# A change to a kernel

A Trainium2 kernel in Tile. Each change is traced through the code before it is run; then its result is given, and at the end why.

## The reference

~~~python
import numpy as np
def setup_inputs():
    batch, m, k, n = 16, 512, 512, 512
    return {
        "a": np.random.randn(batch, k, m).astype(np.float32),
        "b": np.random.randn(batch, n, k).astype(np.float32),
    }
def reference(a: np.ndarray, b: np.ndarray) -> np.ndarray:
    return np.matmul(a.transpose(0, 2, 1), b.transpose(0, 2, 1)).astype(np.float32)
import numpy as _np_drawn
_drawn = setup_inputs
def setup_inputs():
    _np_drawn.random.seed(27415084)
    return _drawn()
~~~

## The kernel

This version passes the check below.

~~~python
from contextlib import ExitStack
import concourse.bass as bass
import concourse.tile as tile
from concourse import bass_utils, mybir
from concourse.masks import make_identity
from concourse._compat import with_exitstack
@with_exitstack
def kernel_body(
    ctx: ExitStack,
    tc: tile.TileContext,
    a: bass.AP,
    b: bass.AP,
    out: bass.AP,
):
    nc = tc.nc
    P = 128
    B, K, M = a.shape
    _, N, _ = b.shape
    KO = K // P
    KJ = KO // 2
    MO = M // P
    NR = 2 * N // P
    assert B % 2 == 0 and B > 8
    f32 = mybir.dt.float32
    cdt = mybir.dt.bfloat16
    a_v = a.rearrange("b (ki ko) m -> b ki ko m", ko=KO)
    b_v = b.rearrange("(p g) (ni r) k -> p (g ni) r k", g=2, r=NR)
    out_v = out.rearrange("b (mi mo) n -> b mi mo n", mo=MO)
    LOADS = 4
    PAIRS = 3
    OUTS = 5
    LAG = 3
    TAIL = 3
    H = B // 2
    STORED = H - (H - OUTS) + 1
    stored = tc.alloc_semaphore("stored")
    all_stored = nc.sync.alloc_register("all_stored")
    with tc.tile_critical():
        sb = lambda name, shape, dt: ctx.enter_context(nc.sbuf_tensor(name, shape, dt))
        ps = lambda name, shape, dt: ctx.enter_context(nc.psum_tensor(name, shape, dt))
        sem = tc.alloc_semaphore
        a_sb = [sb(f"a_sb{s}", [P, KO, M], f32) for s in range(LOADS)]
        b_sb = [sb(f"b_sb{s}", [P, NR, K], f32) for s in range(PAIRS)]
        o_sb = [sb(f"o_sb{s}", [P, 2, MO, N], f32) for s in range(OUTS)]
        a_bf = [sb(f"a_bf{s}", [P, KO, M], cdt) for s in range(2)]
        b_bf = sb("b_bf", [P, NR, K], cdt)
        bt_sb = [sb(f"bt_sb{s}", [P, KJ, N], f32) for s in range(2)]
        identity = sb("identity", [P, P], f32)
        bt_ps = ps("bt_ps", [P, KJ, NR, P], f32)
        o_ps = [ps(f"o_ps{s}", [P, MO // 2, N], f32) for s in range(2)]
        a_in = [sem(f"a_in{s}") for s in range(LOADS)]
        b_in = [sem(f"b_in{s}") for s in range(PAIRS)]
        o_out = [sem(f"o_out{s}") for s in range(OUTS)]
        turned = sem("turned")
        summed = sem("summed")
        last_go = sem("last_go")
        id_go = sem("id_go")
        bc_go = sem("bc_go")
        bt_go = sem("bt_go")
        ac_go = sem("ac_go")
        od_go = sem("od_go")
        oa_go = sem("oa_go")
        def store(eng, j, part=slice(0, 2)):
            eng.dma_start(
                out_v[2 * j + part.start:2 * j + part.stop].rearrange("b p mo n -> p b mo n"),
                o_sb[j % OUTS][:, part],
            ).then_inc(o_out[j % OUTS] if j + OUTS < H else stored, 16)
        def run_sp(sp):
            for i in range(B):
                for p in ([0] if i == 0 else [(i + 1) // 2] if i % 2 and i + 1 < B else []):
                    if p >= PAIRS:
                        sp.wait_ge(turned, p - PAIRS + 1)
                    sp.dma_start(b_sb[p % PAIRS][:], b_v[p]).then_inc(b_in[p % PAIRS], 16)
                s, use = i % LOADS, i // LOADS
                if use:
                    sp.wait_ge(summed, MO * (i - LOADS) + 1)
                if i % 2 == 0 and i // 2 >= OUTS:
                    sp.wait_ge(o_out[i // 2 % OUTS], 16 * (i // 2 // OUTS))
                sp.dma_start(a_sb[s][:], a_v[i]).then_inc(a_in[s], 16)
            for j in range(H - TAIL, H - 1):
                sp.wait_ge(summed, MO * (2 * j + 2) + 3)
                store(sp, j)
            sp.wait_ge(summed, MO * (B - 1) + 3)
            store(sp, H - 1, slice(0, 1))
            sp.wait_ge(last_go, 3)
            store(sp, H - 1, slice(1, 2))
            sp.reg_mov(all_stored, 16 * STORED)
        def run_pool(pool):
            pool.sem_inc(od_go, 1)
            pool.sem_inc(oa_go, 1)
            pool.memset(identity[:], 0.0).then_inc(id_go, 1)
            pool.wait_ge(id_go, 1)
            pool.affine_select(
                out=identity[:],
                in_=identity[:],
                compare_op=mybir.AluOpType.not_equal,
                fill=1.0,
                base=0,
                pattern=[[-1, P]],
                channel_multiplier=1,
            ).then_inc(id_go, 1)
        def cast_a(act, i):
            s = i % LOADS
            act.wait_ge(a_in[s], 16 * (i // LOADS + 1))
            act.copy(a_bf[i % 2][:], a_sb[s][:]).then_inc(ac_go, 1)
        def copy_out(eng, i, rm, go):
            q = rm if isinstance(rm, int) else rm.stop - 1
            eng.wait_ge(summed, MO * i + q + 1)
            copy = eng.copy if eng is nc.scalar else eng.tensor_copy
            h = q // 2
            p = rm - 2 * h if isinstance(rm, int) else slice(None)
            copy(o_sb[i // 2 % OUTS][:, i % 2, rm, :], o_ps[h][:, p, :]).then_inc(go, 1)
        def run_dve(dve):
            def cast_b(p, h):
                n = 3 if h and p + 1 == H else 1
                r = slice(h * NR // 2, (h + 1) * NR // 2)
                dve.wait_ge(b_in[p % PAIRS], 16 * (p // PAIRS + 1))
                dve.tensor_copy(b_bf[:, r, :], b_sb[p % PAIRS][:, r, :]).then_inc(bc_go, n)
            def turn(p, g):
                if g == 0:
                    dve.wait_ge(turned, p + 1)
                dve.tensor_copy(
                    bt_sb[g][:].rearrange("p j (ni r) -> p j ni r", r=NR),
                    bt_ps[:].rearrange("p j r (g ni) -> p g j ni r", g=2)[:, g],
                ).then_inc(bt_go, 1)
            cast_b(0, 0)
            cast_b(0, 1)
            turn(0, 0)
            for p in range(H):
                if p + 1 < H:
                    cast_b(p + 1, 0)
                copy_out(dve, 2 * p, slice(0, 2), od_go)
                turn(p, 1)
                if p + 1 < H:
                    cast_b(p + 1, 1)
                    copy_out(dve, 2 * p + 1, slice(0, 2), od_go)
                    turn(p + 1, 0)
            copy_out(dve, B - 1, slice(0, 2), last_go)
        def run_act(act):
            cast_a(act, 0)
            for i in range(B - 1):
                cast_a(act, i + 1)
                copy_out(act, i, slice(2, 4), oa_go)
                j, odd = divmod(i - LAG, 2)
                if odd and 0 <= j < H - TAIL:
                    store(act, j)
            copy_out(act, B - 1, 2, last_go)
            copy_out(act, B - 1, 3, last_go)
        def run_pe(pe):
            def take(s, n=1):
                pe.wait_ge(s, n).then_inc(s, -n)
            def turn(h):
                take(bc_go)
                w = b_bf[:].bitcast(f32).rearrange("p r (pk j) -> p r j pk", j=KJ)
                for j in range(KJ):
                    for r in range(h * NR // 2, (h + 1) * NR // 2):
                        last = pe.transpose(bt_ps[:, j, r, :], w[:, r, j, :], identity[:])
                if h:
                    last.then_inc(turned, 1)
            def half(x, h):
                a_r = a_bf[x][:].rearrange("p rk (pm rm) -> p rk rm pm", rm=MO)
                bt_h = bt_sb[x][:].bitcast(cdt).rearrange("p j (n h) -> p j h n", h=2)
                if h == 0:
                    if x == 0:
                        take(bt_go)
                    take(ac_go)
                take((od_go, oa_go)[h])
                for q in range(2):
                    for rk in range(KO):
                        last = pe.matmul(
                            o_ps[h][:, q, :],
                            a_r[:, rk, 2 * h + q, :],
                            bt_h[:, rk // 2, rk % 2, :],
                            start=(rk == 0),
                            stop=(rk == KO - 1),
                        )
                    last.then_inc(summed, 1)
            pe.wait_ge(id_go, 2)
            turn(0)
            turn(1)
            with pe.Fori(0, H) as _i:
                half(0, 0)
                half(0, 1)
                take(bt_go)
                turn(0)
                half(1, 0)
                turn(1)
                half(1, 1)
        run_sp(nc.sync)
        run_pool(nc.gpsimd)
        run_dve(nc.vector)
        run_act(nc.scalar)
        run_pe(nc.tensor)
    nc.sync.wait_ge(stored, nc.sync.snap(all_stored))
_INS = ['a', 'b']
_OUTS = [((16, 512, 512), 'float32')]
def kernel(**inputs):
    import numpy as _np
    import concourse.bacc as _bacc
    import concourse.tile as _tile
    from concourse import mybir as _mybir
    from concourse.bass_utils import run_bass_kernel_spmd as _run
    nc = _bacc.Bacc("TRN2", target_bir_lowering=False, num_devices=1)
    arrays, args = {}, []
    for name in _INS:
        a = _np.ascontiguousarray(inputs[name])
        if a.dtype.kind in "iu":
            a = a.astype(_np.int64)
        arrays[f"in_{name}_dram"] = a
        args.append(nc.dram_tensor(f"in_{name}_dram", a.shape, _mybir.dt.from_np(a.dtype), kind="ExternalInput").ap())
    for i, (shape, dtype) in enumerate(_OUTS):
        dt = _mybir.dt.from_np(_np.dtype(dtype))
        args.append(nc.dram_tensor(f"out_{i}_dram", shape, dt, kind="ExternalOutput").ap())
    with _tile.TileContext(nc) as tc:
        kernel_body(tc, *args)
    r = _run(nc, [arrays], core_ids=[0])
    got = tuple(r.results[0][f"out_{i}_dram"] for i in range(len(_OUTS)))
    return got[0]
~~~

## The check

Each version is built for the chip and then run in the instruction-level simulator with its race detector on. The run must end, and the outputs must be finite and agree with the reference within bounds. A version can fail by a data race, a semaphore race, a deadlock, NaN or inf, wrong values, a read of memory that it has not written, or a refusal by the build. The simulator fills memory that was never written with NaN and refuses most reads of bytes that still belong to an earlier tile. Tile gives a tile its slot at its first write; tiles of one tag take their slots in the order in which the code first writes them, while other ready work may be reordered; a deadlock over slots is found when the kernel is built.

## Change 1, to the kernel above

~~~diff
--- before.py
+++ after.py
@@ -32,7 +32,7 @@
     LAG = 3
     TAIL = 3
     H = B // 2
-    STORED = H - (H - OUTS) + 1
+    STORED = H - (H - OUTS) + 2
     stored = tc.alloc_semaphore("stored")
     all_stored = nc.sync.alloc_register("all_stored")
     with tc.tile_critical():
@@ -60,17 +60,20 @@
         ac_go = sem("ac_go")
         od_go = sem("od_go")
         oa_go = sem("oa_go")
-        def store(eng, j, part=slice(0, 2)):
+        def store(eng, j, part=slice(0, 2), mo=slice(0, MO)):
             eng.dma_start(
-                out_v[2 * j + part.start:2 * j + part.stop].rearrange("b p mo n -> p b mo n"),
-                o_sb[j % OUTS][:, part],
+                out_v[2 * j + part.start:2 * j + part.stop, :, mo].rearrange("b p mo n -> p b mo n"),
+                o_sb[j % OUTS][:, part, mo],
             ).then_inc(o_out[j % OUTS] if j + OUTS < H else stored, 16)
         def run_sp(sp):
             for i in range(B):
                 for p in ([0] if i == 0 else [(i + 1) // 2] if i % 2 and i + 1 < B else []):
                     if p >= PAIRS:
                         sp.wait_ge(turned, p - PAIRS + 1)
-                    sp.dma_start(b_sb[p % PAIRS][:], b_v[p]).then_inc(b_in[p % PAIRS], 16)
+                    for r in (slice(0, 1), slice(1, NR)) if p == 0 else (slice(0, NR),):
+                        sp.dma_start(
+                            b_sb[p % PAIRS][:, r, :], b_v[p][:, r, :]
+                        ).then_inc(b_in[p % PAIRS], 16)
                 s, use = i % LOADS, i // LOADS
                 if use:
                     sp.wait_ge(summed, MO * (i - LOADS) + 1)
@@ -82,8 +85,10 @@
                 store(sp, j)
             sp.wait_ge(summed, MO * (B - 1) + 3)
             store(sp, H - 1, slice(0, 1))
+            sp.wait_ge(last_go, 2)
+            store(sp, H - 1, slice(1, 2), slice(0, MO - 1))
             sp.wait_ge(last_go, 3)
-            store(sp, H - 1, slice(1, 2))
+            store(sp, H - 1, slice(1, 2), slice(MO - 1, MO))
             sp.reg_mov(all_stored, 16 * STORED)
         def run_pool(pool):
             pool.sem_inc(od_go, 1)
@@ -114,7 +119,7 @@
             def cast_b(p, h):
                 n = 3 if h and p + 1 == H else 1
                 r = slice(h * NR // 2, (h + 1) * NR // 2)
-                dve.wait_ge(b_in[p % PAIRS], 16 * (p // PAIRS + 1))
+                dve.wait_ge(b_in[p % PAIRS], 16 * (p // PAIRS + (2 if p % PAIRS == 0 else 1)))
                 dve.tensor_copy(b_bf[:, r, :], b_sb[p % PAIRS][:, r, :]).then_inc(bc_go, n)
             def turn(p, g):
                 if g == 0:
~~~

### Trace

1. The diff, hunk by hunk.
 - `STORED` gets `+ 2` in place of `+ 1`: the final count waited for on `stored`.
 - `store` gains `mo`: it slices the third dim of `out_v` and of `o_sb[j % OUTS]`.
 - `run_sp` loads `b_v[p]` for p == 0 as two DMAs, rows r 0:1 and 1:NR, each adding 16 to `b_in[0]`.
 - The tail of `run_sp` adds `sp.wait_ge(last_go, 2)` and a store of batch 15, mo 0:3. The store after `last_go` 3 shrinks to mo 3:4.
 - `cast_b` waits for `16 * (p // PAIRS + (2 if p % PAIRS == 0 else 1))`.

2. Constants: B = 16, H = 8, P = 128, KO = 4, MO = 4, NR = 8, OUTS = 5, PAIRS = 3, TAIL = 3.
 STORED = 8 - 3 + 2 = 7. A store increments `stored` when j + 5 >= 8, so j = 3 to 7. In `run_act`, `odd and 0 <= j < H - TAIL` issues j = 0 to 4, so j = 3 and 4 give two. In `run_sp`, `range(5, 7)` gives j = 5 and 6. Then j = 7 is stored as batch 14 whole, batch 15 mo 0:3 and batch 15 mo 3:4, which is three. The total is 7 DMAs and 112 counts, and `reg_mov(all_stored, 16 * STORED)` holds 112. The final wait asks for every increment and is reachable.

3. Is the new slicing legal and complete? `out_v` is [16, 128, 4, 512]. `out_v[15:16, :, 0:3]` is [1, 128, 3, 512], rearranged to [128, 1, 3, 512]. `o_sb[2][:, 1:2, 0:3]` is [128, 1, 3, 512] too. The second piece is [128, 1, 1, 512] on both sides. Partition is dim 0 of the SBUF operand and the last dim is contiguous. Together they cover mo 0:4 of batch 15 once, with no overlap in DRAM. Default calls pass `slice(0, 4)`, the full range.

4. The split load. `b_sb[0][:, 0:1, :]` and `b_sb[0][:, 1:8, :]` are disjoint, and `b_v[0]` is [128, 8, 512], sliced alike. Could a wait pass with only one landed? The two DMAs can complete in either order, and the Trainium skill's page on DMA: Bandwidth & Descriptors warns that two DMAs in flight on one semaphore can fill each other's count. The only waiters on `b_in[0]` are in `cast_b`. For p = 0 the threshold is 16 * (0 + 2) = 32, the sum of both full increments, so partial counts cannot meet it.
 For p = 3 the threshold is 48: 32 from p = 0 plus 16. For p = 6 it is 64: 48 plus 16. The other slots are unchanged: p = 1, 2 wait for 16, p = 4, 5 for 32, and p = 7 (slot 1) for 48. Slot 1 receives p = 1, 4, 7, which makes 48.

5. Is the p = 3 load into slot 0 still safe? It sits behind `sp.wait_ge(turned, 1)`. The `turned` increment comes from PE's `turn(1)` after both `take(bc_go)`, which follow both casts of p = 0, which followed `b_in[0]` at 32. Both halves of the first load have landed and been read before the reload. p = 6 waits for `turned` 4, after the casts of p = 3. This holds.

6. The store of batch 14. `sp.wait_ge(summed, 4 * 15 + 3)` waits for 63. PE increments `summed` once per q, so 63 is the first group of `half(1, 1)` for i = 15. Before it PE ran `take(od_go)` in `half(1, 0)` and `take(oa_go)` in `half(1, 1)`. Does this cover the copies of i = 14? `od_go` starts at 1 from Pool, and each half consumes one token and frees one by the copy. The token taken for i = 15 is the one the copy of i = 14 gave. Both copies of batch 14 are therefore complete. This line is untouched and closes.

7. The new wait, `sp.wait_ge(last_go, 2)`. The following store reads `o_sb[2][:, 1:2, 0:3]`. Its writers are:
 - `copy_out(dve, B - 1, slice(0, 2), last_go)`: rows 0 and 1, increment 1, from VectorE.
 - `copy_out(act, B - 1, 2, last_go)`: row 2, increment 1, from ScalarE.
 The third increment is `copy_out(act, B - 1, 3, last_go)`: row 3, also ScalarE.
 Which pairs of increments make 2? Either {DVE, ACT row 2} or {ACT row 2, ACT row 3}. ScalarE's queue is strict FIFO, so row 2 precedes row 3, and row 2 is therefore always in the pair. Nothing so far puts DVE's increment in it.

8. Does something else order DVE's copy before ACT's row 3 copy or before the SP store? DVE waits for `summed` >= 4 * 15 + 1 + 1 = 62. ACT row 2 waits for 63 and row 3 for 64. These thresholds order the starts only against PE, which never waits for DVE's copy of i = 15: its last `take(od_go)` consumed the token of i = 14. There is no later `take` after `half(1, 1)` of the last trip, and no PE step between 62 and 64 depends on this copy. SP's earlier wait on `summed` 63 likewise proves only that DVE was permitted to start. DVE and ACT are independent processors, so the pair {ACT row 2, ACT row 3} is permitted by the semaphores.

9. What happens on the likely timing? DVE moves 1024 fp32 per partition out of PSUM at 1x: (120 + 1024) / 0.96 is about 1.2 us from 62. ACT row 2 starts about four N = 512 matmuls later, near 0.9 us, and takes (172 + 512) / 1.2, about 0.6 us. Row 3 starts near 1.7 us and ends near 2.3 us. DVE would normally finish before row 3, so the values would come out right. The order is by timing, not by a semaphore: the count of 2 cannot tell DVE's increment from the second of ACT's.

10. Did the version before have this ambiguity? Its only wait on `last_go` was for 3, the sum of all increments, where every one is required. The retained wait for 3 is still exact. The new wait at a partial sum with two unordered incrementing engines is the difference. The other multi-writer semaphores are clear: `od_go` gets Pool's token first, and DVE's first increment follows `summed` 2, which follows PE's `take` of that token. `stored` and `b_in[0]` are waited for only at full sums of what was issued.

11. Deadlock: `last_go` reaches 2 and then 3 without SP, and `stored` reaches 112, so nothing hangs. SBUF and PSUM sizes are unchanged.

12. Weighing. The load split, the store count and the shapes close. The fault is `sp.wait_ge(last_go, 2)`, met by different sets of increments from VectorE and ScalarE. It is a semaphore ambiguity first; the unordered read of rows 0 and 1 against DVE's write is its consequence, so a report as a data race is the second possibility. Wrong values are unlikely on the simulated timing. The forecast is a semaphore race reported on `last_go`.

Verdict before the run: it fails with a semaphore race (chance of passing: 6 in 100).

### Result

The version failed with a semaphore race.

~~~text
SemaphoreRace: Activation (I-278) increments semaphore 115:last_go from 2 to 3 and is not ordered after SP (I-109)'s wait for it >= 2, which can be met by DVE (I-207) (incremented it to 1) and also by this update: on hardware the wait may pass after either.
~~~

## Trying a fix

Steps 7 and 8 found it: SP's wait (I-109) for last_go >= 2 can be met by DVE's increment (I-207) or by Activation's row 3 (I-278, from 2 to 3). Row 3 needs its own semaphore, so that 2 is a full sum.

~~~diff
--- before.py
+++ after.py
@@ -55,4 +55,5 @@
         summed = sem("summed")
         last_go = sem("last_go")
+        row_go = sem("row_go")
         id_go = sem("id_go")
         bc_go = sem("bc_go")
@@ -88,5 +89,5 @@
             sp.wait_ge(last_go, 2)
             store(sp, H - 1, slice(1, 2), slice(0, MO - 1))
-            sp.wait_ge(last_go, 3)
+            sp.wait_ge(row_go, 1)
             store(sp, H - 1, slice(1, 2), slice(MO - 1, MO))
             sp.reg_mov(all_stored, 16 * STORED)
@@ -151,5 +152,5 @@
                     store(act, j)
             copy_out(act, B - 1, 2, last_go)
-            copy_out(act, B - 1, 3, last_go)
+            copy_out(act, B - 1, 3, row_go)
         def run_pe(pe):
             def take(s, n=1):
~~~

With row 3 on row_go, last_go receives only DVE's copy of rows 0 and 1 and Activation's row 2, so 2 requires both. The last store waits for row_go 1, its only increment. One more semaphore is needed. The seven stores and the 112 on stored stay, and no wait becomes unreachable. The main risk is a fault elsewhere, such as in the split load, that the first report hid. Chance of passing: 93 in 100.

The patched version passed the check.

The pass confirms the forecast: no second fault showed behind the first. The patch cures the fault, since the waits on `last_go` and `row_go` now each ask for the full sum of their semaphore, and it adds no order beyond what the two stores need. It gives up no part of the change and costs one semaphore. The split load passed only together with the rest, and the patched version was not run on a chip.

## Why change 1 failed

An increment that a wait did not count is safe when it is ordered after that wait, or after the increments that the wait counted; it races only when it is ordered after neither. The message reports such an increment: the row 3 copy is not ordered after SP's wait, and it follows the row 2 copy but not DVE's. Before the change the only wait on `last_go` asked for the sum of all its increments, so none was left uncounted.

A chip is exposed too. The Trainium skill's Architecture page says engines run in parallel and synchronize only through semaphores, so SP's store of `slice(0, MO - 1)` may read rows 0 and 1 before DVE has written them. Timing probably hides this most of the time; not run.

The trace in hindsight. The forecast of a semaphore race on `last_go` was right. Steps 7 and 8 decided it.

Step 9 is false in "ACT row 2 starts about four N = 512 matmuls later, near 0.9 us". Between the matmuls of `half(1, 0)` and those of `half(1, 1)` PE also runs `turn(1)`, which is KJ * NR / 2 = 2 * 4 = 8 transposes, and then `take(oa_go)`. The 0.9 us counts only the four matmuls, so row 2 starts later and DVE's margin is wider. The step's times for row 3, 1.7 us and 2.3 us, are too early for the same reason. These timings were not measured and did not carry the forecast.

The patched version keeps the split load, the `mo` slices and the count of 7 stores, and the check found no fault in them.

To carry over. When a wait asks for less than the full count of a semaphore, list the increments that it does not count. Where all increments add the same amount, as the copies here each add 1, each of them must be ordered after the `wait_ge` or after the increments that it counts; if one is ordered after neither, it can stand in for a counted increment, and the wait no longer shows that the counted work is done.
